# A change to a kernel

A Trainium2 kernel in Tile. Each change is traced through the code before it is run; then its result is given, and at the end why.

## The inputs

From the reference program:

~~~python
D_MODEL = 1024
BATCH = 1
SEQ = 512
DEPTH = 1
D_INNER = 2 * D_MODEL
SSD_HEAD_DIM = 64
SSD_HEADS = D_INNER // SSD_HEAD_DIM
SSD_GROUPS = 4
SSD_HEADS_PER_GROUP = SSD_HEADS // SSD_GROUPS
SSD_STATE = 128
CONV_WIDTH = 4
CHUNK = 128
XBC_WIDTH = D_INNER + 2 * SSD_GROUPS * SSD_STATE
DT_MIN = 0.001
DT_MAX = 0.1
POOL_WINDOWS = (2, 4, 8, 16)
POOL_GROUPS = len(POOL_WINDOWS)
POOL_WIDTH = D_MODEL
POOL_GROUP_WIDTH = POOL_WIDTH // POOL_GROUPS
N_BRANCHES = 2
D_FF = 4 * D_MODEL
N_MOD = 6
NORM_EPS = 1e-5
IN_SPLITS = (D_INNER,
             D_INNER + XBC_WIDTH,
             D_INNER + XBC_WIDTH + SSD_HEADS,
             D_INNER + XBC_WIDTH + SSD_HEADS + POOL_WIDTH)
IN_COLS = IN_SPLITS[-1] + N_BRANCHES * D_MODEL
DEPTH_2 = 2
CHUNK_2 = 64
N_META = 16
Q_BLOCK = 128
N_A = max(1, DEPTH_2 // 2)
N_B = DEPTH_2 - N_A
N_HEADS = 8
A_HEAD_DIM = D_MODEL // N_HEADS
A_KV_HEADS = 2
IDX_HEADS = 8
IDX_DIM = 64
TOPK_MAX = 256
A_Q = N_HEADS * A_HEAD_DIM
D_FF_2 = 2816
def setup_inputs(seed=0):
    out = dict(first_inputs(seed))
    for name, value in second_inputs(seed + 1).items():
        if name != "x":
            out[name + "_2"] = value
    return out
def setup_inputs(seed=0):
    import zlib
    import numpy as np
    out = dict(_drawn_inputs(seed))
    spreads = {}
    factors = {'conv_b': 6.65,
     'qn_a_2': 8.0,
     'kn_a_2': 8.0,
     'kn_b_2': 7.225,
     'qn_b_2': 8.0,
     'lam_q1_2': 64.0,
     'lam_k1_2': 64.0,
     'lam_q2_2': 8.0,
     'lam_k2_2': 5.276,
     'conv_b_2': 5.967,
     'subln_b_2': 2.734}
    for name, (base, spread) in spreads.items():
        noise = np.random.default_rng([zlib.crc32(name.encode()), seed]).standard_normal(out[name].shape)
        drawn = base * np.exp(spread * noise) if base else spread * noise
        out[name] = __import__('jax').numpy.asarray(drawn.astype(out[name].dtype))
    for name, factor in factors.items():
        out[name] = (out[name] * factor).astype(out[name].dtype)
    return out
~~~

## The kernel

This version passes the check below. Parts that the changes do not touch are left out, as marked.

~~~python
import math
import numpy as np
import concourse.bass as bass
import concourse.tile as tile
from concourse import mybir
from concourse.masks import make_identity
F32 = mybir.dt.float32
F32R = mybir.dt.float32r
AF = mybir.ActivationFunctionType
ALU = mybir.AluOpType
ADD, SUB, MUL, MAX = ALU.add, ALU.subtract, ALU.mult, ALU.max
D = 1024
S = 512
META = 16
T = S + META
TB = 528
KD = D // 128
NEG = -1e30
GONE = -3e38
CHUNKS = 4
FF2 = 2816
NT2 = FF2 // 128
LAM_INIT = 0.8 - 0.6 * math.exp(-0.3)
BUCKET_EDGES = (8, 12, 16, 23, 32, 46, 64, 91)
KPARTS = (8, 8, 6)
# ... lines 26 to 31 stand in the diff
HB, METAS = 4, (3, 5, 7)
LATE, BEGUN, MORE = 8 // (KD - HB), 2, 6
MAKE = 0
ENDP = 0
SCORES, FILL_S, TOP_S = (8, 2, 2, 2, 2), 0.5, 0
N0, SUM1, ROW1, F = 2, 3, 6, 3
POOL = 71
ZQ = 3
SQ = {0: lambda k: None, 1: lambda k: k.pol, 2: lambda k: k.dve}
# ... lines 41 to 56 left out
def _buckets():
    i = np.arange(128)[:, None]
    u = np.arange(TB)[None, :]
# ... lines 60 to 64 left out
def _prep(I):
# ... lines 66 to 68 left out
    A["xT"] = xT.reshape(KD, 128, S)
# ... lines 70 to 72 left out
    w = I["w_in"][0]
# ... lines 74 to 76 left out
    A["w_in"] = _w_tiles(np.concatenate(
        [dt, dt, dt, dt, g[:, :640], xbc[:, di:], xbc[:, :di], g[:, 640:], u, z], axis=1))
    A["w_bs"] = _w_tiles(I["w_branch_ssd"][0])
    A["pool_w"] = np.concatenate([_w_tiles(I["pool_w"][0, i]) for i in range(4)], axis=0)
    A["w_bp"] = _w_tiles(I["w_branch_pool"][0])
    A["w_out"] = _w_tiles(I["w_out"][0])
# ... lines 83 to 99 left out
    A["bias"] = I["rel_table_2"][_buckets()].transpose(2, 0, 1)
    cols, n = [], 0
    def vec(name, a):
        nonlocal n
        VEC[name] = (n, a.shape[1])
        cols.append(a)
# ... lines 106 to 138 left out
class Weights:
# ... lines 140 to 158 left out
    def scale(self, n):
        k = self.k
        for i in range(self.scaled, n):
            if len(self.plan[i]) == 3:
# ... lines 163 to 165 left out
                (k.dve if kt < KD else k.pol)(w3, w3, gain[:, :, None].to_broadcast([128, kt, n_ // kt]), MUL)
# ... lines 167 to 181 left out
    def get(self, key):
        i = self.used
        assert self.plan[i][0] == key, (self.plan[i][0], key)
        self.used += 1
        self.make(i + 1)
        self.load()
        return self.ready.pop(i)
    def prefetch(self):
        self.make(self.used + self.SPLIT)
        self.load()
class K:
# ... lines 193 to 198 left out
    def t(self, dt=F32, name="t", n=TB):
        x = self.pool.tile([128, TB], dt, name=name, tag="t")
        return x[:, :n] if n != TB else x
    def dve(self, out, in0, in1, op):
        self.nc.vector.tensor_tensor(out, in0, in1, op=op)
    def pol(self, out, in0, in1, op):
        self.nc.gpsimd.tensor_tensor(out, in0, in1, op=op)
    def ts(self, out, x, a, b, op0, op1=None):
        if op1 is None:
            self.nc.vector.tensor_scalar(out, x, a, b, op0=op0)
        else:
            self.nc.vector.tensor_scalar(out, x, a, b, op0=op0, op1=op1)
    def act(self, out, x, f=AF.Identity, **k):
        self.nc.scalar.activation(out, x, f, **k)
    def mm(self, out, a, b, start=True, stop=True):
        self.nc.tensor.matmul(out, a, b, start=start, stop=stop)
    def stt(self, out, in0, scalar, in1, op0, op1, **k):
        self.nc.vector.scalar_tensor_tensor(out, in0, scalar, in1, op0=op0, op1=op1, **k)
    def lo(self, out, x, hi, eng=None):
        (eng or self.nc.vector).tensor_tensor(out, x, hi.bitcast(F32), op=SUB)
    def split(self, x, n=TB, name="a", eng=None):
# ... lines 220 to 231 left out
    def gemm(self, name, i, xs, segs, hooks=None, k0=0, k1=None, hold=False):
        K_ = len(xs)
        k1 = K_ if k1 is None else k1
        for k in range(k0, k1):
            if k % 8 == 0 and (name, i, k) not in self.open:
                self.open[name, i, k] = self.W.get((name, i, k))
            if hooks and k in hooks:
                hooks[k]()
            unit = self.open[name, i, k - k % 8]
            hi, lo = (u[:, (k % 8) * 128:(k % 8) * 128 + 128] for u in unit)
            xh, xl = xs[k]
            for j, (w, x) in enumerate(((hi, xh), (hi, xl), (lo, xh))):
                for ps, sl in segs:
                    self.mm(ps, w, x[:, sl], k == 0 and j == 0, k == K_ - 1 and j == 2)
            if not hold and (k % 8 == 7 or k == K_ - 1):
                del self.open[name, i, k - k % 8]
                self.W.prefetch()
# ... lines 249 to 252 left out
    def mm1(self, name, i, xs, hooks=None):
        ps = self.psum.tile([128, 512], F32, name="mm", tag="mm", bufs=3)
        self.gemm(name, i, xs, [(ps, slice(0, S))], hooks)
        return ps
    def split_bank(self, n, name="mm"):
# ... lines 258 to 266 left out
    def col_sums(self, acc, cols):
        ps = self.sm("ssp")
        for j, c in enumerate(cols):
            self.mm(ps[:, j:j + 1], acc[:, c:c + 128], self.ones[:, 0:1])
        return ps[:, :len(cols)]
    def rsqrt(self, out, x, n_feat, eps):
        self.act(out, x, AF.Sqrt, bias=self.eps[eps][:out.shape[0]], scale=1.0 / n_feat)
        self.nc.vector.reciprocal(out, out)
    def sqrt_table(self):
        x = self.small.tile([128, 1], F32, name="warm", tag="warm")
        self.act(x, self.ones[:, 0:1], AF.Sqrt)
    def exp_table(self):
        x = self.small.tile([128, 1], F32, name="warm", tag="warm")
        self.act(x, self.ones[:, 0:1], AF.Exp)
# ... lines 281 to 286 left out
        (eng or self.nc.vector).tensor_tensor(acc, acc, sq, op=ADD)
        return acc
    def plan(self):
        A, p = self.A, []
        u = lambda name, i, src=None: p.extend(self.units(name, i, A[name][i] if src is None else src))
        for k in range(KD):
            p.append((("w_in0", k), A["w_in"][0:6, :, k, :].rearrange("m p c -> p m c")))
# ... lines 294 to 304 stand in the diff
            for m in range(16):
                u("w_up", 16 * half + m)
            for m in range(KD):
                u(f"w_down", (m, half), A["w_down"][m][:, 16 * half:16 * half + 16, :])
        for i in range(5):
            u("w_ia", i)
        for j in range(3):
            p.append((("w_va", j), A["w_va"][:, 3 * j:min(3 * j + 3, KD), :].rearrange("p k n -> p (k n)")))
# ... lines 313 to 318 left out
        head = lambda name, i, g: p.append(self.units(name, i, A[name][i])[0] + (lambda: g(0, 8),))
        head("w_kb", 0, kvg)
        for i in range(8):
# ... lines 322 to 324 left out
            if i % 2 == 0:
                for j in range(2):
                    p.append((("w_vb", i // 2, j), A["w_vb"][i // 2][j].rearrange("p k n -> p (k n)"),
# ... lines 328 to 330 left out
        for m in range(KD):
            p.append((("w_ob", m), A["w_ob"][m][:, 0:HB, :].rearrange("p k c -> p (k c)")))
        for m in range(0, KD, LATE):
            p.append((("w_ob2", m), A["w_ob"][m:m + LATE, :, HB:KD, :].rearrange("m p k c -> p m (k c)")))
# ... lines 335 to 344 left out
    def build(self):
        tc, nc = self.tc, self.nc
        with tc.tile_pool(name="consts", bufs=1) as self.consts, \
                tc.tile_pool(name="small", bufs=3) as self.small, \
                tc.tile_pool(name="wp", bufs=4) as self.wp, \
                tc.tile_pool(name="pool", bufs=POOL) as self.pool, \
                tc.tile_pool(name="dram", bufs=1, space=bass.MemoryType.DRAM) as self.dram, \
# ... lines 352 to 362 left out
            self.W = Weights(self, self.plan())
            self.block2(*self.block1())
    def mod_steps(self, j0, j1):
# ... lines 366 to 372 left out
        def step(i, by=None):
            c = self.cs[:, 512 * (i % 2):512 * (i % 2) + 512]
            total = self.modp[:, 2 * j0 + i:2 * j0 + i + 1]
            if by == "pool":
                self.pol(pieces[i], pieces[i], c, MUL)
# ... lines 378 to 401 left out
    def rows1(self, r):
        ps = self.sm("rb")
        for j, c in enumerate(self.TOK4):
            self.mm(ps[:, c:c + 128], r[:, j:j + 1].to_broadcast([128, 128]), self.ident)
        return ps
    def rtok(self, acc, n_feat, eps=1e-5):
        ps = self.col_sums(acc, self.TOK4)
        r = self.small.tile([128, 8], F32, name="rtok", tag="rtok")
        self.rsqrt(r[:, :4], ps, n_feat, eps)
        return r
    def block1(self):
        nc, A, v, t, stt, dve, act = self.nc, self.A, self.v, self.t, self.stt, self.dve, self.act
        with self.tc.tile_pool(name="psum1", bufs=1, space=bass.MemoryType.PSUM) as self.psum, \
                self.tc.tile_pool(name="b1", bufs=1) as b1:
            self.banks, self.b1 = False, b1
            self.cs = b1.tile([128, 1024], F32, name="cs")
            self.junk = [t(mybir.dt.bfloat16, "junk", 512) for _ in range(2)]
            self.mod = b1.tile([128, 48], F32, name="mod")
            self.modp = b1.tile([128, 96], F32, name="modp")
            nc.sync.dma_start(self.cs, A["c"].partition_broadcast(128))
            xs = []
            for k in range(KD):
                x = t(F32, "x", S)
                nc.sync.dma_start(x, A["xT"][k])
                xs.append(x)
            nc.sync.dma_start(self.vecs, A["vecs"])
            la, sa, _, n = self.mod_steps(8, 16)
            lb, sb, _, _ = self.mod_steps(0, 8)
# ... lines 430 to 433 left out
            for k in range(self.W.RAW):
                ada(k)
                self.W.load(k + 1)
            ada(self.W.RAW)
            make_identity(nc, self.ident)
            for i in range(2):
# ... lines 440 to 442 left out
                self.ts(self.cs[:, q], self.cs[:, q], 0.5, None, MUL)
                stt(self.cs[:, q], th, 1.0, self.cs[:, q], ADD, MUL)
            nc.scalar.preload_act_table_set(LN_EXP)
            ps, rs = self.sm("ssp"), t(F32, "rs", S)
            acc = None
            for k in range(KD):
                acc = self.add_square(acc, xs[k])
                if k % 4 == 3:
                    self.mm(ps, self.ones, acc, k == 3, k == KD - 1)
                    acc = None
            act(rs, ps, AF.Ln, bias=self.eps[1e-5], scale=1.0 / D)
            act(rs, rs, AF.Exp, scale=-0.5)
            am = b1.tile([128, 8], F32, name="am")
            P = [self.psum.tile([128, 512], F32, name=tag, tag=tag, bufs=3 if tag == "mm" else 1)
                 for tag in ("mm", "mm", "mm", "yd", "yo", "st")]
            h = [(t(F32R, "hh", S), t(F32R, "hl", S)) for _ in range(KD)]
            def dots(k):
                if k:
                    sb(2 * k + 1, "pool")
                sa(2 * k)
                yield
                sb(2 * k + 1, "act" if k else None)
                sa(2 * k + 1)
                sb(2 * k)
# ... lines 467 to 470 left out
            for _ in dots(0):
                self.W.make(1)
            for k in range(KD):
                if k + self.W.RAW + 1 < KD:
                    ada(k + self.W.RAW + 1)
# ... lines 476 to 478 left out
                act(h[k][0], x, bias=b)
                ahead = dots(k + 1) if k < KD - 1 else iter(())
                next(ahead, None)
                self.stt(h[k][1], x, b, h[k][0].bitcast(F32), ADD, SUB)
                self.W.make(k + 2)
                for _ in ahead:
                    pass
                hi, lo = self.W.get(("w_in0", k))
                for j, ps in enumerate(P):
                    c = slice(128 * j, 128 * j + 128)
                    for i, (w, y) in enumerate(((hi, h[k][0]), (hi, h[k][1]), (lo, h[k][0]))):
                        self.mm(ps, w[:, c], y, k == 0 and i == 0, k == KD - 1 and i == 2)
                if k == 3:
                    self.consts1(b1)
            self.W.prefetch()
            self.P = P
            mix, gm = self.mixer(h, b1)
            self.tail1(mix, gm, b1)
            hs, acc1, acc2, hg = self.mlp1()
        return hs, acc1, acc2, hg
    def shifted(self, h, x, b):
        self.act(h[0], x, bias=b)
        self.stt(h[1], x, b, h[0].bitcast(F32), ADD, SUB)
    def consts1(self, b1):
        nc = self.nc
        o = VEC["cw0"][0]
        self.cwh = b1.tile([128, 120], F32, name="cwh")
# ... lines 506 to 514 stand in the diff
    def softplus_scan(self, ps):
        nc, stt, dve, ts = self.nc, self.stt, self.dve, self.ts
        x, e, z, p = [self.t(F32, f"dt{i}", 128) for i in range(4)]
        a, acs = self.t(F32, "a", 128), self.t(F32, "acs", 128)
        self.act(self.acol, self.v("a_log"), AF.Exp)
        for c in range(CHUNKS):
            q = slice(32 * c, 32 * c + 32)
            ts(x[q], ps[q, 128 * c:128 * c + 128], self.v("dt_bias")[q], None, ADD)
        stt(e, x, -1.0, x, MUL, MAX)
        self.act(e, e, AF.Exp, scale=-1.0)
        def first():
            ts(z, e, 2.0, None, ADD)
# ... lines 527 to 529 left out
            ts(p, e, 1.0 / 17, None, MUL)
# ... lines 531 to 533 left out
        def third():
            stt(z, p, 1.0, z, ADD, MUL)
            ts(x, x, 0.0, None, MAX)
            stt(x, z, 2.0, x, MUL, ADD)
            ts(a, x, self.acol, -1.0, MUL, MUL)
            nc.vector.tensor_tensor_scan(acs, self.ones, a, 0.0, op0=MUL, op1=ADD)
            self.acs_d = self.dram.tile([128, 128], F32, name="acs_d")
            nc.sync.dma_start(self.acs_d, acs)
        def fourth():
# ... lines 543 to 551 stand in the diff
        w = lambda j: self.cwh[:, 24 * j + i:24 * j + i + 1]
        c, th, y = self.t(F32, "cv", S), self.t(F32, "th", S), self.t(F32, "xbc", S)
        self.act(c, ps, bias=w(4), scale=w(3))
        for j in (1, 2, 3):
            stt(c[:, j:], ps[:, :S - j], w(3 - j), c[:, j:], MUL, ADD)
        self.act(th, c, AF.Tanh)
        stt(y, th, 1.0, c, ADD, MUL)
        return y
    def ssd_load(self, c, g):
        t, nc = self.t, self.nc
        cc = 32 * c + 8 * g
        flat = self.acs_d.rearrange("h l -> (h l)")
        u = {"c": c, "g": g, "cc": cc, "tok": slice(128 * c, 128 * c + 128), "E": []}
        for i in range(2):
            e = t(F32, "E", 512)
            r0 = (cc + 4 * i) * 128
            nc.sync.dma_start(e, flat[r0:r0 + 512].partition_broadcast(128))
            u["E"].append(e)
        if c:
            u["ea"] = t(F32, "ea", 512)
            for hh in range(2):
                src = bass.AP(tensor=flat.tensor, offset=flat.offset + (cc + hh) * 128,
# ... lines 574 to 576 left out
    @staticmethod
    def h3(x, n=8):
        return x.rearrange("p (h l) -> p h l", h=n)
    def ssd_in(self, u):
        nc, h3 = self.nc, self.h3
        c, g, cc, tok = u["c"], u["g"], u["cc"], u["tok"]
        B, C, X = self.xbc[g], self.xbc[4 + g], self.xbc[8 + 4 * g:12 + 4 * g]
# ... lines 584 to 590 stand in the diff
        for i in range(4):
            nc.tensor.transpose(tp[:, 128 * i:128 * i + 128], X[i][:, tok], self.ident)
        dec = self.small.tile([128, 16], F32, name="dec", tag="dec")
        for i, e in enumerate(u["E"]):
            lst = h3(e, 4)[:, :, 127:128].rearrange("p h l -> p (h l)")
            self.dve(dec[:, 4 * i:4 * i + 4], lst, self.acs_tok[:, cc + 4 * i:cc + 4 * i + 4], SUB)
            nc.vector.tensor_copy(dec[:, 8 + 4 * i:12 + 4 * i], lst)
# ... lines 598 to 609 stand in the diff
            nc.scalar.copy(bt, sb[:, 128:256])
            u["bt"] = bt
            u["xw"] = self.t(F32, "xw", 512)
            self.pol(h3(u["xw"]), h3(u["xdt"]), dec[:, 0:8, None].to_broadcast([128, 8, 64]), MUL)
        if c:
# ... lines 615 to 621 stand in the diff
        if c:
            yo = u["yo"] = self.psum.tile([128, 512], F32, name="yo", tag="yo")
            for i in range(4):
                self.mm(yo[:, 128 * i:128 * i + 128], self.state[g][:, 128 * i:128 * i + 128],
                        self.xbc[4 + g][:, u["tok"]])
        for h in range(8):
            self.mm(yd[64 * (h % 2):64 * (h % 2) + 64, 128 * (h // 2):128 * (h // 2) + 128],
                    xdt[:, 64 * h:64 * h + 64], E[h // 4][:, 128 * (h % 4):128 * (h % 4) + 128])
        if c < CHUNKS - 1:
            st = u["st"] = self.psum.tile([128, 512], F32, name="st", tag="st")
            self.mm(st, u["bt"], u["xw"])
    def ssd_end(self, u):
        c, g, h3 = u["c"], u["g"], self.h3
# ... lines 635 to 640 left out
        if c == 0:
            self.state[g] = self.t(F32, "state", 512)
            self.nc.scalar.copy(self.state[g], u["st"])
        elif c < CHUNKS - 1:
            s = self.state[g]
            self.pol(h3(s), h3(s), u["dec"][:, 8:16, None].to_broadcast([128, 8, 64]), MUL)
            self.dve(s, s, u["st"], ADD)
    def ssd_add(self, u):
        for i in range(4):
            n = 4 * u["g"] + i
            X = self.xbc[8 + n][:, u["tok"]]
            self.stt(X, X, self.v("d_skip", n), u["y"][:, 128 * i:128 * i + 128], MUL, ADD)
# ... lines 653 to 672 stand in the diff
        res = []
        for m in range(2):
            ps = self.psum.tile([128, 512], F32, name="mm", tag="mm", bufs=3)
            for k in range(2):
                c = slice(((gi % 2) * 4 + 2 * m + k) * 128, ((gi % 2) * 4 + 2 * m + k) * 128 + 128)
                for j, (w, x) in enumerate(((0, 0), (0, 1), (1, 0))):
                    self.mm(ps, unit[w][:, c], ps_[k][x], k == 0 and j == 0, k == 1 and j == 2)
            sc = self.v("pool_scale", 2 * gi + m)
            hi, lo = self.t(F32R, "yph", S), self.t(F32R, "ypl", S)
            self.act(hi, ps, scale=sc)
            self.stt(lo, ps, sc, hi.bitcast(F32), MUL, SUB)
            res.append((hi, lo))
        return res
    def mixer(self, h, b1):
        nc, t, stt, dve, act = self.nc, self.t, self.stt, self.dve, self.act
        self.softplus_scan(self.P[0])
        gates = []
        def gate(ps):
            th = t(F32, "gate", S)
            act(th, ps, AF.Tanh, scale=0.5)
            gates.append(th)
# ... lines 694 to 696 left out
        for i in range(24):
            if i == 22:
                self.ssd_in(U[0])
                self.ssd_mask(U[0])
            self.xbc.append(self.conv_silu(self.mm1("w_in", 6 + i, h), i))
            self.run()
            if i == 14:
                U = [self.ssd_load(0, 0)]
            if i == 18:
                U.append(self.ssd_load(0, 1))
# ... lines 707 to 715 stand in the diff
            else:
                pool_in(U_ORDER[i - 11])
            if i < 14:
                U.append(self.ssd_load(*divmod(i + 2, 4)))
            if i < 15:
                self.ssd_in(U[i + 1])
            self.ssd_out(U[i])
            self.ssd_end(U[i])
            if i < 15:
# ... lines 725 to 752 stand in the diff
        def rows(g):
            rr[g] = self.rows1(rr[g])
        def norm(g, *tiles):
            for i in tiles:
                n, y = 4 * g + i, self.xbc[8 + 4 * g + i]
                stt(y, y, self.v("ssd_norm", n), rr[g], MUL, MUL)
                yn[n] = t(F32R, "yh", S), t(F32R, "yl", S)
                nc.scalar.copy(yn[n][0], y)
            for i in tiles:
                n = 4 * g + i
                self.lo(yn[n][1], self.xbc[8 + n], yn[n][0])
        def z_tile(n, ps):
            y = self.xbc[8 + n]
            th = t(F32, "zt", S)
# ... lines 767 to 788 stand in the diff
                hooks = {1: lambda: sums(g - 1), 7: lambda: rows(g - 1)}
            z_tile(n, self.mm1("w_in", 49 + n, h, hooks))
            if g and i:
                norm(g - 1, *((), (0,), (1, 2), (3,))[i])
        mix, P = [], {}
        self.sqrt_table()
        def bs(m, k0, k1, hooks=None):
            if m not in P:
                P[m] = self.psum.tile([128, 512], F32, name="mm", tag="mm", bufs=3)
            self.gemm("w_bs", m, yn, [(P[m], slice(0, S))], hooks, k0, k1)
        for m in range(KD):
            if m == 0:
# ... lines 801 to 804 left out
                self.W.make(self.W.used + 2)
# ... lines 806 to 811 left out
            self.pol(gs[m], gs[m], gp[m], ADD)
            mix.append(self.split(gs[m], S, "m"))
            self.run(3)
        gm = b1.tile([128, 8], F32, name="gm")
        self.ts(gm, self.mod[:, 16:24], 0.5, None, MUL)
        return mix, gm
    def tail1(self, mix, gm, b1):
        nc, A, v, t, stt, dve, act = self.nc, self.A, self.v, self.t, self.stt, self.dve, self.act
        acc, xs, xa = None, [], []
        for m in range(KD):
            x = t(F32, "x", S)
            nc.sync.dma_start(x, A["xT"][m])
            xs.append(x)
        self.run(len(self.side))
        af = b1.tile([128, 8], F32, name="af")
        stt(af, self.mod[:, 32:40], 1.0, v("norm_mlp", 0, 8), ADD, MUL)
        self.sqrt_table()
        h = [(t(F32R, "hh", S), t(F32R, "hl", S)) for _ in range(KD)]
        rb, R, P = {}, {}, {}
        half = lambda f: slice(256 * f, 256 * f + 256)
        def add(m, ps, c):
            nonlocal acc
            x = xs[m][:, c]
            stt(x, ps, gm[:, m:m + 1], x, MUL, ADD)
            sq = t(F32, "sq", S) if acc is None else t(F32, "sq", x.shape[1])
            act(sq if acc is not None else sq[:, c], x, AF.Square)
            if acc is None:
                acc = sq
            else:
                dve(acc[:, c], acc[:, c], sq, ADD)
            if len(xa) == m:
                xa.append(t(F32, "xa", S))
            self.ts(xa[m][:, c], x, af[:, m:m + 1], None, MUL)
        def sums(f):
            R[f] = self.small.tile([128, 8], F32, name="rtok", tag="rtok")
            self.rsqrt(R[f][:, :2], self.col_sums(acc, self.TOK4[2 * f:2 * f + 2]), D, 1e-5)
        def rows(f):
            rb[f] = self.sm("rb")
            for j in range(2):
                self.mm(rb[f][:, 128 * j:128 * j + 128], R[f][:, j:j + 1].to_broadcast([128, 128]), self.ident)
        def norm(f, tiles):
            c = half(f)
            low = None
            for k in tiles:
                x, b = xa[k][:, c], self.mod[:, 24 + k:25 + k]
                dve(x, x, rb[f][:, :256], MUL)
                act(h[k][0][:, c], x, bias=b)
                if low:
                    stt(*low)
                low = h[k][1][:, c], x, b, h[k][0][:, c].bitcast(F32), ADD, SUB
            stt(*low)
        everything = slice(0, S)
        for m in range(KD - 2):
            ps = self.mm1("w_out", m, mix)
            add(m, ps, everything)
        ends = (KD - 2, KD - 1)
        for f in range(2):
            for m in ends:
                if not f:
                    P[m] = self.psum.tile([128, 512], F32, name="mm", tag="mm", bufs=3)
# ... lines 872 to 876 left out
                self.gemm("w_out", m, mix, [(P[m][:, half(f)], half(f))], hooks, hold=not f)
                if not f or m == ends[0]:
                    add(m, P[m][:, half(f)], half(f))
            self.W.make(self.W.used + 2)
        norm(0, range(N0))
        self.W.make(self.W.used + 3)
        add(ends[1], P[ends[1]][:, half(1)], half(1))
        norm(0, range(N0, KD))
        self.up = []
        U = [self.psum.tile([128, 512], F32, name=x, tag=x, bufs=3 if x == "mm" else 1)
             for x in ("mm", "mm", "mm", "yd")[:F]]
# ... lines 888 to 902 left out
    def mlp1(self):
        nc, A, v, t, stt, dve, act = self.nc, self.A, self.v, self.t, self.stt, self.dve, self.act
        xs, h = self.xs, self.h
        for half in range(2):
            us = []
            for m in range(16):
                ps = self.mm1("w_up", half * 16 + m, h) if half or m >= len(self.up) else self.up[m]
                r, u = t(F32, "r", S), t(F32, "u", S)
                hi, lo = t(F32R, "uh", S), t(F32R, "ul", S)
# ... lines 912 to 915 left out
                us.append((hi, lo))
# ... lines 917 to 919 left out
            for m in range(KD):
                ps = self.mm1("w_down", (m, half), us)
                stt(xs[m], ps, self.mod[:, 40 + m:41 + m], xs[m], MUL, ADD)
                if half:
                    fin.add(m, xs[m])
        return fin.state()
    def gain(self, x, name, m):
# ... lines 927 to 929 left out
        self.stt(lo, x, g, hi.bitcast(F32), MUL, SUB)
        return hi, lo
    def rows2(self, r, evac):
        ps = self.sm("rows"), self.sm("rows")
        for j, c in enumerate(COLS):
            n = 16 if j == 0 else 128
            o = ps[0][:, c:c + n] if j < 4 else ps[1][:, 0:n]
            self.mm(o, r[:, j:j + 1].to_broadcast([128, 128]), self.ident[:, :n])
        evac(slice(0, 400), ps[0][:, 0:400])
        evac(slice(400, T), ps[1][:, 0:128])
    def rows_pair(self, r, h, evac):
        ps = self.sm("rows"), self.sm("rows")
        for j, c in enumerate(COLS):
            n = 16 if j == 0 else 128
            o = ps[0][:, c:c + n] if j < 4 else ps[1][:, 0:n]
            for i in range(2):
                self.mm(o[64 * i:64 * i + 64], r[:, j, h + i:h + i + 1].to_broadcast([128, 64]),
# ... lines 947 to 949 left out
    class Norm:
        def __init__(self, k, acc):
            self.k, self.acc = k, acc
        def rsqrt(self, out, sums):
            k = self.k
            k.act(out, sums, AF.Ln, bias=k.eps[1e-6], scale=1.0 / D)
        def one(self):
            k = self.k
            rb = self.rb = k.t(F32, "rb")
            for i in range(2):
                c = slice(264 * i, 264 * i + 264)
                ps = k.sm("nb")[:, 0:264]
                k.mm(ps, k.ones, self.acc[:, c])
                self.rsqrt(rb[:, c], ps)
            k.act(rb, rb, AF.Exp, scale=-0.5)
        def tokens(self):
            k = self.k
            self.r = k.small.tile([128, 8], F32, name="rtok", tag="rtok")
            self.rsqrt(self.r[:, :5], k.col_sums(self.acc, COLS))
            k.act(self.r[:, :5], self.r[:, :5], AF.Exp, scale=-0.5)
        def hooks(self):
            return {6: self.one}
    class FirstNorm(Norm):
        def __init__(self, k, acc1, acc2, hs):
            self.k, self.acc1, self.acc2, self.hs = k, acc1, acc2, hs
        def one(self):
            k = self.k
            r1 = self.r1 = k.small.tile([128, 8], F32, name="r1", tag="r1", bufs=1)
            m = k.small.tile([128, 8], F32, name="r2", tag="r2", bufs=1)
            self.r = k.small.tile([128, 8], F32, name="rtok", tag="rtok")
# ... lines 980 to 992 left out
        def first(self, i):
# ... lines 994 to 997 left out
            for x in self.hs[3 * i:3 * i + 3]:
                k.pol(x, x, self.rb1, MUL)
    def block2(self, hs, acc1, acc2, hg):
        nc = self.nc
        with self.tc.tile_pool(name="b2", bufs=1) as c, \
                self.tc.tile_pool(name="psum2", bufs=1, space=bass.MemoryType.PSUM) as self.psum:
            self.b2 = c
            self.halves = c.tile([128, 128], F32, name="halves")
            self.sum_all, self.sum_halves = [
                {F32: x, F32R: c.tile([128, 128], F32R, name=f"sums{i}")} for i, x in enumerate((self.ones, self.halves))]
# ... lines 1008 to 1017 left out
            nc.gpsimd.memset(self.halves, 0.0)
            for q in (slice(0, 64), slice(64, 128)):
                nc.gpsimd.memset(self.halves[q, q], 1.0)
            nc.vector.tensor_copy(self.sum_halves[F32R], self.halves)
# ... lines 1022 to 1026 left out
    def finish(self, hs, gains, start=0):
        st = {"acc": None, "hg": []}
        def add(m):
            st["acc"] = self.add_square(st["acc"], hs[m])
            if gains == "none":
                st["hg"].append(self.split(hs[m], T, "h"))
            elif gains:
                st["hg"].append(self.gain(hs[m], gains, m))
        return st, add
    def ffn(self, l, hs, norm, hg):
        nc, A, v, t, stt, dve, act = self.nc, self.A, self.v, self.t, self.stt, self.dve, self.act
        c0 = 12 if l else 0
        N = T - c0
        st, add = self.finish(hs, None if l else "none")
        k0, hooks = 0, norm.hooks()
        for part, n in enumerate(KPARTS):
            cs = []
            def conv(ps, i):
# ... lines 1045 to 1047 left out
                act(x, u, bias=v(f"fb{l}", i), scale=w(2))
# ... lines 1049 to 1051 left out
            for j in range(k0, k0 + n):
                cv = []
                for i in (2 * j, 2 * j + 1):
                    ps = self.mm2(f"w_up2_{l}", i, hg, c0, T, hooks)
                    hooks = None
                    cv.append(conv(ps, i))
# ... lines 1058 to 1060 left out
                cs.append(self.split(cv[0], N, "c"))
# ... lines 1062 to 1071 left out
            for m in range(KD):
                down(m, n - 1 if m < 2 else 0, n)
                if l == 0:
                    self.evac(hs[m], P.pop(m), hs[m], ADD)
                    if last:
                        add(m)
# ... lines 1078 to 1085 left out
    def logits(self, terms, L):
        parts = [(slice(0, L), self.sm("lg")[:, :L])] if L <= 512 else self.split_bank(L, "lg")
        for c, ps in parts:
            for j, (q, k) in enumerate(terms):
                self.mm(ps, q, k[:, c], j == 0, j == len(terms) - 1)
# ... lines 1091 to 1106 left out
    def head_sums(self, sq, ones, dim):
        f = self.t(F32, "hf")
        for c in self.HALVES:
            S_ = self.sm("hs")[:, 0:264]
            for y in sq:
                self.mm(S_, ones[y.dtype], y[:, c], y is sq[0], y is sq[-1])
            self.act(f[:, c], S_, AF.Ln, bias=self.eps[1e-6], scale=1.0 / dim)
        self.act(f, f, AF.Exp, scale=-0.5)
        return f
    def head_end(self, x, f, col):
        if col is None:
            (self.pol if ENDP else self.dve)(x, x, f, MUL)
        else:
            self.stt(x, x, col, f, MUL, MUL)
    def head_tiles(self, tiles, first, xs, norm, ones, dim, done, by, when, after=None):
# ... lines 1122 to 1132 left out
        for key, name, i, col in tiles:
            if not name:
                for n, _ in enumerate(key(i)):
# ... lines 1136 to 1140 left out
                continue
            x = self.t(F32, "hd")
            late = None
            for half, c in enumerate(self.HALVES):
                ps = self.sm("hq")[:, :264]
                for k in range(0, KD, 2):
# ... lines 1147 to 1150 left out
                    if 4 * half + k // 2 == MAKE:
                        self.W.make(self.W.used + 2)
# ... lines 1153 to 1165 left out
    def pair_keys(self, x, eng=None):
        Y = [self.t(F32R, "kx"), self.t(F32R, "kx")]
        for y, p, q in zip(Y, self.PARTS, self.PARTS[::-1]):
# ... lines 1169 to 1171 left out
    def query_slots(self, n):
        self.zq = [[self.t(F32R, "qz") for _ in range(2)] for _ in range(n)]
        for Z in self.zq:
            for z, q in zip(Z, self.PARTS[::-1]):
                self.nc.gpsimd.memset(z[q].bitcast(F32), 0.0)
    def pair_queries(self, x, slot, eng=None):
        Z, Q = self.zq[slot], [self.t(F32R, "qx"), self.t(F32R, "qx")]
        for z, y, p, q in zip(Z, Q, self.PARTS, self.PARTS[::-1]):
# ... lines 1180 to 1185 left out
    def load_bias(self, src):
        b = self.t(F32, "bias")
        self.nc.sync.dma_start(b, src)
        return b
    def layer_a(self, hs, norm, hg):
        nc, A, v, t, stt, dve, act = self.nc, self.A, self.v, self.t, self.stt, self.dve, self.act
        self.bias = [self.load_bias(A["bias"][h]) for h in range(8)]
        self.bias_d = self.dram.tile([8, 128, TB], F32, name="bias_d")
        self.query_slots(4)
        qi, hooks = [], norm.hooks()
        for i in range(5):
# ... lines 1197 to 1199 left out
            qi.append(self.pair_queries(x, i, nc.gpsimd) if i < 4 else self.pair_keys(x))
        ki, r = qi.pop(), norm.r
        wu = [self.W.get(("w_va", j)) for j in range(3)]
        vt, sel, topk = {}, {}, []
        def values(j):
            c, ps = COLS[j], self.sm("tg")
            for k in range(KD):
                hi, lo = (u[:, 264 * (k % 3):264 * (k % 3) + 264] for u in wu[k // 3])
                for s, (x, y) in enumerate(((hg[k][0], hi), (hg[k][1], hi), (hg[k][0], lo))):
                    self.mm(ps[:, :264], x[:, c:c + 128], y, k == 0 and s == 0, k == KD - 1 and s == 2)
            if j == ORDER[1]:
                self.W.make(self.W.used + 1)
            for h in range(2 * j, min(2 * j + 2, 8)):
                b = self.bias[h]
                act(b, b, scale=-1.0)
                nc.gpsimd.memset(b[0:64, 464:T], -NEG)
                nc.sync.dma_start(self.bias_d[h], b)
                nc.gpsimd.tensor_copy(self.bias0[0:16, 16 * h:16 * h + 16], self.bias[h][0:16, 400:416])
# ... lines 1218 to 1346 left out
        self.bias = [None] * 8
# ... lines 1348 to 1354 left out
    def attn_out(self, name, ao, hs, gains, P):
        st, add = self.finish(hs, gains)
# ... lines 1357 to 1374 left out
        self.act(x, x, AF.Exp, bias=least, scale=-1.0, accum_out=total)
# ... lines 1376 to 1388 left out
    def turn(self, u):
        nc, b, p = self.nc, u["b"], u["p"]
        tp = self.sm("tp")
# ... lines 1392 to 1407 left out
    def meta_steps(self, heads, maps, combine, out):
# ... lines 1409 to 1435 left out
        def turn():
            tp, p = self.sm("mt"), d["x"][0]
# ... lines 1438 to 1456 left out
    def layer_b(self, hs, norm, hx):
        nc, A, v, t, stt, dve, act = self.nc, self.A, self.v, self.t, self.stt, self.dve, self.act
# ... lines 1459 to 1505 left out
        def stat():
            return self.small.tile([128, 16], F32, name="sn", tag="sn", bufs=6)
# ... lines 1508 to 1515 left out
        def turn_o(o, n, w=4):
            tp = self.sm("ot")
# ... lines 1518 to 1624 left out
        def early():
            for m in range(KD):
                unit = None
                for i, c in list(enumerate(self.HALVES))[::-1]:
                    for k in range(0, HB, 2):
                        while not set(range(k + 2)) <= ready[1] or not i and not set(range(k + 2)) <= ready[0]:
                            yield False
                        unit = unit or self.W.get(("w_ob", m))
# ... lines 1633 to 1671 left out
        st, add = self.finish(hs, "ln_ffn1")
        unit = begun[0]
        for m in range(KD):
            if m and m % LATE == 0:
                unit = self.W.get(("w_ob2", m))
# ... lines 1677 to 1686 left out
class Entry:
# ... lines 1688 to 1694 left out
    def add(self, m, x):
        k, y = self.k, self.hs[m]
        self.acc1 = k.add_square(self.acc1, x, k.nc.gpsimd)
        k.ts(y[:, META:T], x, k.v("norm_final", m), None, MUL)
        self.acc2 = k.add_square(self.acc2, y, k.nc.gpsimd)
        self.hg.append(k.gain(y, "ln_attn0", m))
    def state(self):
# ... lines 1702 to 1714 left out
~~~

## The check

Each version is built for the chip and then run in the instruction-level simulator with its race detector on. The run must end, and the outputs must be finite and agree with the reference within bounds. A version can fail by a data race, a semaphore race, a deadlock, NaN or inf, wrong values, a read of memory that it has not written, or a refusal by the build. The simulator fills memory that was never written with NaN and refuses most reads of bytes that still belong to an earlier tile. Tile gives a tile its slot at its first write; tiles of one tag take their slots in the order in which the code first writes them, while other ready work may be reordered; a deadlock over slots is found when the kernel is built.

## Change 1, to the kernel above

~~~diff
--- before.py
+++ after.py
@@ -26,6 +26,9 @@
 LAG_A = (2, 4, 6)
 LAG_B = (2, 4, 6)
 U_ORDER = (6, 7, 4, 5, 2, 3, 0, 1)
+POOLED = {13: 3, 15: 2}
+POOL_Z = (-1, 3, 2, -2, 1, 0, -3)
+Z_FIRST = -min(POOL_Z)
 AHEAD = 5
 HS = 5
 MDELAY = 0
@@ -294,11 +297,12 @@
         for i in list(range(6, 41)) + [41 + i for i in U_ORDER]:
             u("w_in", i)
         pw = lambda i: p.append((("pool_w", i), A["pool_w"][4 * i:4 * i + 4].rearrange("m p k c -> p m (k c)")))
-        pw(1)
-        u("w_in", 49)
-        u("w_in", 50)
-        pw(0)
-        for n, r in (("w_bp", range(8)), ("w_in", range(51, 65)), ("w_bs", range(8)), ("w_out", range(8))):
+        for x in POOL_Z:
+            if x in (3, 1):
+                pw(x // 2)
+            elif x < 0:
+                u("w_in", 48 - x)
+        for n, r in (("w_bp", range(8)), ("w_in", range(49 + Z_FIRST, 65)), ("w_bs", range(8)), ("w_out", range(8))):
             for i in r:
                 u(n, i)
         for half in range(2):
@@ -506,9 +510,9 @@
         self.ts(self.cwh, self.vecs[:, o:o + 120], 0.5, None, MUL)
         self.acol = b1.tile([128, 1], F32, name="acol")
         self.maskT = b1.tile([128, 128], F32, name="maskT")
-        nc.gpsimd.memset(self.maskT, 0.0)
+        nc.gpsimd.memset(self.maskT, 1.0)
         nc.gpsimd.affine_select(self.maskT, self.maskT, pattern=[[1, 128]], compare_op=ALU.is_ge,
-                                fill=NEG, base=0, channel_multiplier=-1)
+                                fill=0.0, base=0, channel_multiplier=-1)
         self.inv = b1.tile([128, 16], F32, name="inv")
         for i in range(16):
             nc.gpsimd.memset(self.inv[:, i:i + 1], 1.0 / (i + 1))
@@ -543,9 +547,10 @@
             tp = self.sm("tp")
             nc.tensor.transpose(tp[:, 0:128], acs, self.ident)
             nc.tensor.transpose(tp[:, 128:256], x, self.ident)
-            tok = self.b1.tile([128, 256], F32, name="dttok")
-            nc.vector.tensor_copy(tok, tp[:, 0:256])
-            self.acs_tok, self.dt_tok = tok[:, 0:128], tok[:, 128:256]
+            tok = self.b1.tile([128, 384], F32, name="dttok")
+            nc.vector.tensor_copy(tok[:, 0:256], tp[:, 0:256])
+            ts(tok[:, 256:384], tp[:, 0:128], -1.0, None, MUL)
+            self.acs_tok, self.dt_tok, self.less_tok = tok[:, 0:128], tok[:, 128:256], tok[:, 256:384]
         self.side += [first, second, third, lambda: None, fourth]
     def conv_silu(self, ps, i):
         stt = self.stt
@@ -584,7 +589,7 @@
         last = c == CHUNKS - 1
         sb = self.sm("scb")
         u["sc"] = sb[:, 0:128]
-        self.mm(u["sc"], B[:, tok], C[:, tok])
+        self.mm(sb[:, 384:512], B[:, tok], C[:, tok])
         if not last:
             nc.tensor.transpose(sb[:, 128:256], B[:, tok], self.ident)
         tp = self.sm("tp")
@@ -598,12 +603,12 @@
         self.act(dec, dec, AF.Exp)
         u["xdt"] = self.t(F32, "xdt", 512)
         self.dve(h3(u["xdt"]), h3(tp), self.dt_tok[:, cc:cc + 8, None].to_broadcast([128, 8, 64]), MUL)
+        self.dve(u["sc"], sb[:, 384:512], self.maskT, MUL)
         for i, e in enumerate(u["E"]):
             for h in range(4):
                 k = cc + 4 * i + h
                 eh = e[:, 128 * h:128 * h + 128]
-                self.stt(eh, eh, self.acs_tok[:, k:k + 1], self.maskT, SUB, ADD)
-            self.act(e, e, AF.Exp)
+                self.act(eh, eh, AF.Exp, bias=self.less_tok[:, k:k + 1])
         u["dec"] = dec
         if not last:
             bt = self.b1.tile([128, 128], F32, name="bt", tag="bt", bufs=2)
@@ -615,7 +620,7 @@
             self.act(u["ea"], u["ea"], AF.Exp)
     def ssd_mask(self, u):
         for e in u["E"]:
-            self.dve(self.h3(e, 4), self.h3(e, 4), u["sc"][:, None, :].to_broadcast([128, 4, 128]), MUL)
+            self.stt(self.h3(e, 4), self.h3(e, 4), 1.0, u["sc"][:, None, :].to_broadcast([128, 4, 128]), ALU.min, MUL)
     def ssd_out(self, u):
         c, g, E, xdt = u["c"], u["g"], u["E"], u["xdt"]
         yd = u["yd"] = self.psum.tile([128, 512], F32, name="yd", tag="yd")
@@ -653,20 +658,16 @@
     def pooled(self, gi, *us):
         stt, dve, t = self.stt, self.dve, self.t
         win = 2 << gi
-        out = []
-        for u, add in zip(us, (dve, self.pol)):
+        res = []
+        for u in us:
             w, n = u, 1
             while n < win:
                 w2 = t(F32, "pw")
-                add(w2[:, 2 * n - 1:], w[:, 2 * n - 1:], w[:, n - 1:TB - n], ADD)
+                dve(w2[:, 2 * n - 1:], w[:, 2 * n - 1:], w[:, n - 1:TB - n], ADD)
                 w, n = w2, 2 * n
-            out.append((u, w))
-        res = []
-        for u, w in out:
-            p, f = t(F32, "pp", S), self.small.tile([128, 16], F32, name="pf", tag="pf")
+            stt(w[:, 16:15 + win], w[:, 16:15 + win], float(win), self.inv[:, :win - 1], MUL, MUL)
+            p = t(F32, "pp", S)
             stt(p, w[:, 16:], 1.0 / win, u[:, 16:], MUL, SUB)
-            dve(f[:, :win - 1], w[:, 16:15 + win], self.inv[:, :win - 1], MUL)
-            dve(p[:, :win - 1], f[:, :win - 1], u[:, 16:15 + win], SUB)
             res.append(p)
         return res
     def pool_mix(self, gi, ps_, unit):
@@ -707,9 +708,10 @@
         us = {}
         def pool_in(i, hooks=None):
             u = us[i] = t(F32, "u")
-            nc.gpsimd.memset(u[:, 0:16], 0.0)
+            nc.vector.memset(u[:, 0:16], 0.0)
             nc.scalar.copy(u[:, 16:], self.mm1("w_in", 41 + i, h, hooks))
-        self.state = {}
+        self.state, halves = {}, {}
+        pooled = lambda gi: self.pooled(gi, us[2 * gi], us[2 * gi + 1])
         for i in range(16):
             if i < 11:
                 gate(self.mm1("w_in", 30 + i, h))
@@ -725,28 +727,21 @@
                 self.ssd_mask(U[i + 1])
             self.ssd_add(U[i])
             U[i] = None
+            if i in POOLED:
+                halves[POOLED[i]] = pooled(POOLED[i])
         gs, gp = gates[:8], gates[8:]
         self.mods_side(16, 24)
         self.mods_side(24, 40)
         yp = [None] * 8
-        pooled = lambda gi: self.pooled(gi, us[2 * gi], us[2 * gi + 1])
         parts = lambda ps: [self.split(p, S, "p") for p in ps]
-        halves = {}
         def prepare(*groups):
             for gi in groups:
                 halves[gi] = parts(halves[gi])
-        halves[3] = pooled(3)
-        pool_in(U_ORDER[5])
-        halves[2] = pooled(2)
-        pool_in(U_ORDER[6], {4: lambda: prepare(3)})
+        pool_in(U_ORDER[5], {4: lambda: prepare(3)})
+        pool_in(U_ORDER[6], {4: lambda: prepare(2)})
         halves[1] = pooled(1)
-        pool_in(U_ORDER[7], {4: lambda: prepare(2)})
-        unit = self.W.get(("pool_w", 1))
-        for gi in (3, 2):
-            yp[2 * gi:2 * gi + 2] = self.pool_mix(gi, halves[gi], unit)
-            if gi == 3:
-                halves[0] = pooled(0)
-        self.W.prefetch()
+        pool_in(U_ORDER[7], {4: lambda: prepare(1)})
+        halves[0] = pooled(0)
         yn, accs, rr = [None] * 16, {}, {}
         def sums(g):
             rr[g] = self.rtok(accs[g], 512)
@@ -767,22 +762,21 @@
             act(th, ps, AF.Tanh, scale=0.5)
             stt(th, th, 1.0, ps, ADD, MUL)
             stt(y, th, 0.5, y, MUL, MUL)
-            if n != 1:
-                squares(n)
-        def squares(n):
             accs[n // 4] = self.add_square(accs.get(n // 4), self.xbc[8 + n], nc.gpsimd)
-        z_tile(0, self.mm1("w_in", 49, h, {4: lambda: prepare(1, 0)}))
-        z_tile(1, self.mm1("w_in", 50, h))
-        unit = self.W.get(("pool_w", 0))
-        for gi in (1, 0):
-            yp[2 * gi:2 * gi + 2] = self.pool_mix(gi, halves[gi], unit)
-        squares(1)
-        self.W.prefetch()
+        for x in POOL_Z:
+            if x >= 0:
+                if x in (3, 1):
+                    unit = self.W.get(("pool_w", x // 2))
+                yp[2 * x:2 * x + 2] = self.pool_mix(x, halves[x], unit)
+                if x in (2, 0):
+                    self.W.prefetch()
+                continue
+            z_tile(-1 - x, self.mm1("w_in", 48 - x, h, {4: lambda: prepare(0)} if x == -1 else None))
         for m in range(KD):
             ps = self.mm1("w_bp", m, yp)
             stt(gp[m], gp[m], 1.0, ps, ADD, MUL)
             self.run(3)
-        for n in range(2, 16):
+        for n in range(Z_FIRST, 16):
             g, i = divmod(n, 4)
             hooks = {}
             if g and i == 1:
~~~

### Trace

1. Hunks in order.
- Constants: `POOLED`, `POOL_Z`, `Z_FIRST = 3`.
- `plan`: weight order after `w_in` 41+i follows `POOL_Z`; the later `w_in` range starts at 52.
- `consts1`: `maskT` becomes 1/0 instead of 0/NEG.
- `fourth`: `tok` grows to 384 columns; `less_tok` = -acs transposed, read from PSUM `tp`.
- `ssd_in`: scores go to `sb[:, 384:512]`; VectorE writes `sc` = scores × mask into `sb[:, 0:128]`; Exp per head with bias, no mask before it.
- `ssd_mask`: `min(e, 1.0) * sc`.
- `pooled`: all adds on VectorE; edge correction in place in `w`; tag "pf" removed.
- `mixer`: memset of `u` on VectorE; `pooled(3)`, `pooled(2)` move into the SSD loop; `prepare` hooks shift; `squares` merged; `POOL_Z` loop; z loop starts at 3.

2. Does the plan match the `get` order? Plan: x=-1 gives `w_in` 49; 3 gives `pool_w` 1; 2 nothing; -2 gives 50; 1 gives `pool_w` 0; 0 nothing; -3 gives 51; then `w_bp`, then 52..64. The mixer loop asks for the same: `48 - x`, `x // 2`, and `z_tile(n, mm1("w_in", 49 + n))` for n = 3..15 is 52..64. z tiles 0, 1, 2 come from `-1 - x`. `pool_mix(2)` and `pool_mix(0)` reuse the `unit` fetched at 3 and 1, with `gi % 2` picking columns. The assert in `get` holds.

3. Are `us` and `halves` written before use? Loop trips 11..15 run `pool_in(U_ORDER[0..4])` = 6, 7, 4, 5, 2. At i=13 `pooled(3)` needs `us[6]`, `us[7]` (trips 11, 12); at i=15 `pooled(2)` needs `us[4]`, `us[5]` (trips 13, 14). After the loop 3, 0, 1 arrive; `pooled(1)` follows `pool_in(3)`, `pooled(0)` follows `pool_in(1)`. Each `prepare(g)` fires once after its `pooled(g)`, `prepare(0)` inside z tile 0, before `pool_mix(0)`. Each group is split exactly once.

4. `pooled` values. win=2: n=1, `w2[:, 1:] = u[:, 1:] + u[:, 0:527]`. win=16: the last stage writes `w2[:, 15:]` from `w[:, 15:]` and `w[:, 7:520]`, both inside the previous stage's written `[7:]`. Since win ≥ 2, `w` is never `u`, so the in-place scale leaves `u` intact. Column 16+t gets `w * win / (t+1)`, then `/ win` minus `u`: the old `w * inv - u`, with power-of-two factors exact. Reads start at column 16, written in every case.

5. Mask. `affine_select` keeps the input where column − partition ≥ 0 and fills elsewhere. With memset 1.0 and fill 0.0 the kept triangle (l ≥ s) is the one that held 0.0 before. Orientation is unchanged.

6. `less_tok`. `ts(tok[:, 256:384], tp[:, 0:128], -1.0, None, MUL)` reads the transposed `acs` from PSUM on VectorE, one PSUM input, fp32 out to SBUF. It is set in `fourth` together with `acs_tok`, which `ssd_in` already reads, so it exists at i=22. Index k = cc+4i+h reaches 96+24+7 = 127, inside 128 columns. Growth is 512 bytes per partition in `b1`; the total cannot be formed, and the "pf" tag (3 × 64 bytes, padded) goes away.

7. Bank `sb`. TensorE writes 384:512 (matmul) and 128:256 (transpose); neither accumulates, so a second `first_mm` clears bits only. The Trainium skill, "PSUM — Partial Sum Buffer", states that VectorE may write 4-byte dtypes to PSUM and take at most one tensor input from it. `dve(u["sc"], sb[:, 384:512], self.maskT, MUL)` has one PSUM input and fp32 output; the `ssd_mask` stt has `e` in SBUF and `sc` in PSUM. The new VectorE write and the ScalarE read of `sb[:, 128:256]` share a bank within one tile, which Tile serialises. `sc` is written before `ssd_mask` reads it. The body of `sm` is left out; `rows1` writes all four 128-column blocks of an `sm` tile and `tp` is used to column 512, so 384:512 fits.

8. The exponent. `e` holds acs[head, l] broadcast over partitions; the bias is -acs[head, s] per partition s. The activation computes exp(acs[l] − acs[s]) over all 128×128 entries. `a = x * acol * -1.0` is negative, so `acs` falls along tokens. For l < s the argument is positive, largest at l=0, s=127: the sum of dt·A over 127 tokens. The old code added NEG first and got 0 there.

9. Does that overflow? fp32 exp overflows above about 88.7, a mean dt·A of 0.7 per token over 127 tokens. The draw of `a_log` and `dt_bias` is left out. The printed range has `DT_MAX = 0.1` for the bias alone; the projection is added before softplus, and `conv_b` scaling does not touch it. With 32 heads, 4 chunks and A = exp(`a_log`), a head with dt near 0.1 needs A of about 7; any head with larger A or with dt lifted by the projection exceeds it. Overflow in some head is likely, not proved from printed lines.

10. What follows an overflow? The Trainium skill, "ScalarE activation tables: per-element evaluation and per-set limits", says inputs above the high threshold take a saturation cubic; the value Exp gives there is not stated. An fp32 evaluation yields +inf. That inf is written into `e` in SBUF by `self.act(eh, eh, AF.Exp, ...)`. The next reader is `stt(e, e, 1.0, sc, ALU.min, MUL)`: min(inf, 1) = 1, times `sc`, which is finite scores × 0.0 = 0 in the masked triangle. Result 0, no inf × 0. In the kept triangle the argument is ≤ 0 and min changes nothing. `dec` takes column 127 of `e` before the Exp, ordered by Tile as write-after-read. The diagonal subtracts the same fp32 bits, giving exp(0). So outputs are finite and equal to the old values; the inf lives only between the activation and `ssd_mask`.

11. Is the transient inf a failure? The check asks for finite outputs, and also lists NaN or inf as a failure mode. Kernel tiles already carry unwritten columns, but no instruction shown produces or reads a non-finite value. Whether the simulator rejects one in an instruction's output or input, the Trainium skill does not say. The only reader clamps it.

12. Slots of tag "t" (71). During trips 13..15 `pooled(3)` adds, per `u`, a chain of up to two live "pw" tiles and one "pp", after which the `u` is freed: net zero, peak about three more. In those trips 24 `xbc`, 16 gates, 16 `h`, 4 states already make 60, plus `us` and SSD units (E, E, ea, xdt, xw, two to three units in flight). That is tight. At chunk 3 `xw` is absent and B/C tiles and states are freed group by group from trip 12 on, which yields room at 13 and 15. All `pooled` inputs are earlier in program order, so its "pw" tiles free without later work. An exact count needs left-out lines; a slot deadlock stays possible. `squares(1)` moving earlier changes ScalarE and GpSimd order under tracked dependencies.

13. Weighing. Order of weights, pooling arithmetic and PSUM operands close. Two risks remain: the inf of step 9, met first at run time in `ssd_in(U[0])` onward, and a slot deadlock at build, unproved. The riskiest new access is the unmasked Exp, closed for outputs by `ALU.min` with 1.0 before the multiply by the zero-masked `sc`. On the printed lines the outputs stay finite and right, so the forecast is a pass, with a stop on the transient inf as the main alternative.

Verdict before the run: it passes the check (chance of passing: 55 in 100).

### Result

The version produced NaN or inf.

~~~text
NonfiniteError: dt.float32@E_1204_set:[[528, 128], [1, 128]]_acted has 21 nonfinite elements, 0.128173828125%
~~~

## Trying a fix

Step 9 found this overflow. `E_1204_set`, 128 by 128, is one head's `eh` after the unmasked `AF.Exp`; its 21 nonfinite elements of 16384 make 0.128173828125%. `ALU.min` in `ssd_mask` comes too late, so the argument itself must be held at or below zero.

~~~diff
--- before.py
+++ after.py
@@ -609,4 +609,5 @@
                 k = cc + 4 * i + h
                 eh = e[:, 128 * h:128 * h + 128]
+                self.ts(eh, eh, self.acs_tok[:, k:k + 1], None, ALU.min)
                 self.act(eh, eh, AF.Exp, bias=self.less_tok[:, k:k + 1])
         u["dec"] = dec
~~~

With `eh` capped at `acs_tok`, adding `less_tok`, its exact negative, gives at most zero, so Exp stays within 1. The kept triangle is unchanged because `acs` falls along tokens, and the other one is multiplied by zero. `dec` reads column 127 before the cap. No tile is added. The stop came near the first SSD unit, so a fault in the later pooling or z order may still show. Chance of passing: 84 in 100.

The patched version passed the check.

The run confirms that capping the argument before the Exp cures the fault. It was not run on a chip. The forecast's "The stop came near the first SSD unit" is a guess: the message names a tile, not a unit. The cap gives up part of the change, since each unit again has eight per-head VectorE instructions before its Exps. `ALU.min` in `ssd_mask` is now redundant and could go.

## Why change 1 failed

The deciding rule comes from the message: the simulator stops on a non-finite activation result, whatever later instructions do with it. Before the change, the `stt` with `self.maskT, SUB, ADD` protected these lines, because it added `NEG` to the masked entries ahead of the Exp.

By the code, min(inf, 1.0) times a zero `sc` is 0, so likely only the checker objects (not run). What Exp returns above its high threshold on a chip, and so any harm there, is not settled here.

The trace in hindsight. Steps 8 to 10 found the overflowing Exp; steps 11 and 13 misjudged it. Step 11 closed on "The only reader clamps it", and step 13 called the Exp "closed for outputs by `ALU.min`". Both steps named the stop as a possibility, but the forecast of a pass rested on outputs alone being tested for finiteness. The printed check lists NaN or inf as a failure beside finite outputs. With step 9 calling overflow likely, a stop on the inf outranked a pass.

Step 11's "no instruction shown produces or reads a non-finite value", if read of the changed code, contradicts step 10, which has the new Exp writing inf into `e`. The slot deadlock of step 12 did not arise: the failing version built, and the patched version keeps the same `pooled` placement and passed.

To carry over. When a change moves a mask or clamp from before an Exp to after it, bound the Exp's argument over the masked entries too; if it can pass about 88.7, this simulator stops on the inf at the activation even when the next instruction clamps it.
